# Split-precision expert down projection with staged weight and activation halves, plus reordering in the modulation and output-projection phases

A Trainium2 kernel in raw Bass, reviewed for correctness before it was run.

## The reference

~~~python
import math
import jax, jax.numpy as jnp
from jax import lax
import numpy as np
D_MODEL = 1024
BATCH = 1
SEQ = 1024
DEPTH = 1
GRID_W = 64
CTX_LEN = 256
HEAD_DIM = 64
DIFF_HEADS = 4
DIFF_V_DIM = 2 * HEAD_DIM
GQA_HEADS = 8
GQA_KV_HEADS = 2
MIX_WIDTH = DIFF_HEADS * DIFF_V_DIM + GQA_HEADS * HEAD_DIM
IN_SIZES = (DIFF_HEADS * 2 * HEAD_DIM, DIFF_HEADS * 2 * HEAD_DIM, DIFF_HEADS * DIFF_V_DIM,
            GQA_HEADS * HEAD_DIM, GQA_KV_HEADS * HEAD_DIM, GQA_KV_HEADS * HEAD_DIM)
IN_WIDTH = sum(IN_SIZES)
ROPE_THETA = 10000.0
Q_BLOCK = 128
N_EXPERTS = 64
N_GROUPS = 8
TOPK_GROUPS = 4
TOP_K = 8
EXPERT_DIM = 256
SHARED_DIM = 256
ROUTED_SCALE = 2.5
EXPERT_BLOCK = 256
N_MOD = 6
EPS = 1e-6
kernel_name = "hybrid_diffattn_gqa_moe_dit_block"
def rmsnorm(x, g):
    xf = x.astype(jnp.float32)
    y = xf * lax.rsqrt(jnp.mean(xf * xf, axis=-1, keepdims=True) + EPS)
    return (y * g.astype(jnp.float32)).astype(x.dtype)
def modulate(h, shift, scale):
    return h * (1.0 + scale) + shift
def rope_rotate(x, ang):
    q = ang.shape[-1]
    shape = (1, ang.shape[0]) + (1,) * (x.ndim - 3) + (q,)
    cos = jnp.cos(ang).reshape(shape).astype(x.dtype)
    sin = jnp.sin(ang).reshape(shape).astype(x.dtype)
    a, b = x[..., :q], x[..., q:]
    return jnp.concatenate([a * cos - b * sin, a * sin + b * cos], axis=-1)
def rope_2d(x, ang_row, ang_col):
    half = x.shape[-1] // 2
    return jnp.concatenate([rope_rotate(x[..., :half], ang_row),
                            rope_rotate(x[..., half:], ang_col)], axis=-1)
def attend(q, k, v, scale):
    b, s, hq, d = q.shape
    hk, dv = k.shape[2], v.shape[-1]
    g = hq // hk
    nblk = s // Q_BLOCK
    qb = q.reshape(b, nblk, Q_BLOCK, hk, g, d).swapaxes(0, 1)
    def one_block(qi):
        sc = jnp.einsum("bqhgd,bkhd->bhgqk", qi, k, preferred_element_type=jnp.float32) * scale
        p = jax.nn.softmax(sc, axis=-1).astype(v.dtype)
        return jnp.einsum("bhgqk,bkhe->bqhge", p, v)
    o = lax.map(one_block, qb)
    return o.swapaxes(0, 1).reshape(b, s, hq, dv)
def project(h, w_in, q_g, k_g):
    b, L, _ = h.shape
    p = h @ w_in
    offs = [int(o) for o in np.cumsum(IN_SIZES)[:-1]]
    dq, dk, dv, gq, gk, gv = jnp.split(p, offs, axis=-1)
    dq = dq.reshape(b, L, DIFF_HEADS, 2, HEAD_DIM)
    dk = dk.reshape(b, L, DIFF_HEADS, 2, HEAD_DIM)
    dv = dv.reshape(b, L, DIFF_HEADS, DIFF_V_DIM)
    gq = rmsnorm(gq.reshape(b, L, GQA_HEADS, HEAD_DIM), q_g)
    gk = rmsnorm(gk.reshape(b, L, GQA_KV_HEADS, HEAD_DIM), k_g)
    gv = gv.reshape(b, L, GQA_KV_HEADS, HEAD_DIM)
    return dq, dk, dv, gq, gk, gv
def mix_groups(dq, dk, dv, gq, gk, gv, lam, lam_init, subln_g):
    b, L = dq.shape[:2]
    sc = HEAD_DIM ** -0.5
    o1 = attend(dq[:, :, :, 0], dk[:, :, :, 0], dv, sc)
    o2 = attend(dq[:, :, :, 1], dk[:, :, :, 1], dv, sc)
    o_diff = rmsnorm(o1 - lam.astype(o2.dtype) * o2, subln_g) * (1.0 - lam_init)
    o_gqa = attend(gq, gk, gv, sc)
    return jnp.concatenate([o_diff.reshape(b, L, -1), o_gqa.reshape(b, L, -1)], axis=-1)
def swiglu(h, wg, wu, wd):
    return (jax.nn.silu(h @ wg) * (h @ wu)) @ wd
def moe(h, w_router, router_bias, w_eg, w_eu, w_ed, w_sg, w_su, w_sd):
    t, d = h.shape
    s = jax.nn.sigmoid(jnp.dot(h, w_router, preferred_element_type=jnp.float32))
    s_sel = s + router_bias.astype(jnp.float32)
    grp = s_sel.reshape(t, N_GROUPS, N_EXPERTS // N_GROUPS)
    grp_score = lax.top_k(grp, 2)[0].sum(-1)
    _, top_groups = lax.top_k(grp_score, TOPK_GROUPS)
    group_mask = jnp.any(top_groups[..., None] == jnp.arange(N_GROUPS), axis=1)
    expert_mask = jnp.repeat(group_mask, N_EXPERTS // N_GROUPS, axis=1)
    _, idx = lax.top_k(jnp.where(expert_mask, s_sel, -jnp.inf), TOP_K)
    w = jnp.take_along_axis(s, idx, axis=1)
    w = w / jnp.sum(w, axis=-1, keepdims=True) * ROUTED_SCALE
    n = t * TOP_K
    flat_e = idx.reshape(-1)
    flat_tok = jnp.repeat(jnp.arange(t, dtype=jnp.int32), TOP_K)
    flat_w = w.reshape(-1)
    order = jnp.argsort(flat_e)
    se, stok, sw = flat_e[order], flat_tok[order], flat_w[order]
    counts = jnp.bincount(flat_e, length=N_EXPERTS)
    start = jnp.cumsum(counts) - counts
    padded = (counts + EXPERT_BLOCK - 1) // EXPERT_BLOCK * EXPERT_BLOCK
    block_end = jnp.cumsum(padded)
    pstart = block_end - padded
    dest = pstart[se] + (jnp.arange(n) - start[se])
    n_blocks = (n + EXPERT_BLOCK - 1) // EXPERT_BLOCK + N_EXPERTS
    n_pad = n_blocks * EXPERT_BLOCK
    tok_buf = jnp.full((n_pad,), t, jnp.int32).at[dest].set(stok)
    w_buf = jnp.zeros((n_pad,), jnp.float32).at[dest].set(sw)
    block_expert = jnp.minimum(
        jnp.searchsorted(block_end, jnp.arange(n_blocks) * EXPERT_BLOCK, side="right"), N_EXPERTS - 1)
    h_pad = jnp.concatenate([h, jnp.zeros((1, d), h.dtype)], axis=0)
    def run_block(args):
        tok, wt, e = args
        y = swiglu(h_pad[tok], w_eg[e], w_eu[e], w_ed[e])
        return y * wt[:, None].astype(y.dtype)
    y_blocks = lax.map(run_block, (tok_buf.reshape(n_blocks, EXPERT_BLOCK),
                                   w_buf.reshape(n_blocks, EXPERT_BLOCK), block_expert))
    routed = jax.ops.segment_sum(y_blocks.reshape(n_pad, d), tok_buf, num_segments=t + 1)[:t]
    return routed + swiglu(h, w_sg, w_su, w_sd)
def setup_inputs(seed: int = 0) -> dict:
    key = jax.random.key(seed)
    ks = jax.random.split(key, 32)
    f32 = jnp.float32
    def nrm(k, shape, scale):
        return jax.random.normal(k, shape, f32) * scale
    def gain(k, shape):
        return 1.0 + 0.1 * jax.random.normal(k, shape, f32)
    L, D = DEPTH, D_MODEL
    return {
        "x": nrm(ks[0], (BATCH, SEQ, D), 1.0),
        "c": nrm(ks[1], (BATCH, D), 1.0),
        "ctx": nrm(ks[2], (BATCH, CTX_LEN, D), 1.0),
        "c_ctx": nrm(ks[3], (D,), 1.0),
        "w_mod": nrm(ks[4], (L, D, N_MOD * D), D ** -0.5),
        "b_mod": nrm(ks[5], (L, N_MOD * D), 0.02),
        "g_pre_mix": gain(ks[6], (L, D)),
        "g_post_mix": gain(ks[7], (L, D)),
        "w_in": nrm(ks[8], (L, D, IN_WIDTH), D ** -0.5),
        "q_norm_g": gain(ks[9], (L, HEAD_DIM)),
        "k_norm_g": gain(ks[10], (L, HEAD_DIM)),
        "lambda_q1": nrm(ks[11], (L, HEAD_DIM), 0.1),
        "lambda_k1": nrm(ks[12], (L, HEAD_DIM), 0.1),
        "lambda_q2": nrm(ks[13], (L, HEAD_DIM), 0.1),
        "lambda_k2": nrm(ks[14], (L, HEAD_DIM), 0.1),
        "subln_g": gain(ks[15], (L, DIFF_V_DIM)),
        "w_out": nrm(ks[16], (L, MIX_WIDTH, D), MIX_WIDTH ** -0.5),
        "g_pre_ffn": gain(ks[17], (L, D)),
        "g_post_ffn": gain(ks[18], (L, D)),
        "w_router": nrm(ks[19], (L, D, N_EXPERTS), D ** -0.5),
        "router_bias": nrm(ks[20], (L, N_EXPERTS), 0.01),
        "w_exp_gate": nrm(ks[21], (L, N_EXPERTS, D, EXPERT_DIM), D ** -0.5),
        "w_exp_up": nrm(ks[22], (L, N_EXPERTS, D, EXPERT_DIM), D ** -0.5),
        "w_exp_down": nrm(ks[23], (L, N_EXPERTS, EXPERT_DIM, D), EXPERT_DIM ** -0.5),
        "w_sh_gate": nrm(ks[24], (L, D, SHARED_DIM), D ** -0.5),
        "w_sh_up": nrm(ks[25], (L, D, SHARED_DIM), D ** -0.5),
        "w_sh_down": nrm(ks[26], (L, SHARED_DIM, D), SHARED_DIM ** -0.5),
    }
def reference(x, c, ctx, c_ctx, w_mod, b_mod, g_pre_mix, g_post_mix, w_in, q_norm_g, k_norm_g,
              lambda_q1, lambda_k1, lambda_q2, lambda_k2, subln_g, w_out, g_pre_ffn, g_post_ffn,
              w_router, router_bias, w_exp_gate, w_exp_up, w_exp_down, w_sh_gate, w_sh_up, w_sh_down):
    b, s, d = x.shape
    rows = s // GRID_W
    row_ids = jnp.repeat(jnp.arange(rows), GRID_W).astype(jnp.float32)
    col_ids = jnp.tile(jnp.arange(GRID_W), rows).astype(jnp.float32)
    n_freq = HEAD_DIM // 4
    inv_freq = ROPE_THETA ** (-jnp.arange(n_freq, dtype=jnp.float32) / n_freq)
    ang_row = row_ids[:, None] * inv_freq
    ang_col = col_ids[:, None] * inv_freq
    for l in range(DEPTH):
        lam_init = 0.8 - 0.6 * math.exp(-0.3 * l)
        lam = (jnp.exp(jnp.sum(lambda_q1[l].astype(jnp.float32) * lambda_k1[l].astype(jnp.float32)))
               - jnp.exp(jnp.sum(lambda_q2[l].astype(jnp.float32) * lambda_k2[l].astype(jnp.float32)))
               + lam_init)
        mod = jax.nn.silu(c) @ w_mod[l] + b_mod[l]
        mod_c = jax.nn.silu(c_ctx) @ w_mod[l] + b_mod[l]
        sh1, sc1, gt1, sh2, sc2, gt2 = jnp.split(mod[:, None, :], N_MOD, axis=-1)
        csh1, csc1, cgt1, csh2, csc2, cgt2 = jnp.split(mod_c, N_MOD)
        h = modulate(rmsnorm(x, g_pre_mix[l]), sh1, sc1)
        hc = modulate(rmsnorm(ctx, g_pre_mix[l]), csh1, csc1)
        dq, dk, dv, gq, gk, gv = project(h, w_in[l], q_norm_g[l], k_norm_g[l])
        dqc, dkc, dvc, gqc, gkc, gvc = project(hc, w_in[l], q_norm_g[l], k_norm_g[l])
        dq, dk = rope_2d(dq, ang_row, ang_col), rope_2d(dk, ang_row, ang_col)
        gq, gk = rope_2d(gq, ang_row, ang_col), rope_2d(gk, ang_row, ang_col)
        mixed = mix_groups(dq, jnp.concatenate([dkc, dk], axis=1), jnp.concatenate([dvc, dv], axis=1),
                           gq, jnp.concatenate([gkc, gk], axis=1), jnp.concatenate([gvc, gv], axis=1),
                           lam, lam_init, subln_g[l])
        x = x + gt1 * rmsnorm(mixed @ w_out[l], g_post_mix[l])
        h2 = modulate(rmsnorm(x, g_pre_ffn[l]), sh2, sc2)
        y = moe(h2.reshape(b * s, d), w_router[l], router_bias[l], w_exp_gate[l], w_exp_up[l],
                w_exp_down[l], w_sh_gate[l], w_sh_up[l], w_sh_down[l]).reshape(b, s, d)
        x = x + gt2 * rmsnorm(y, g_post_ffn[l])
        if l + 1 < DEPTH:
            mixed_c = mix_groups(dqc, dkc, dvc, gqc, gkc, gvc, lam, lam_init, subln_g[l])
            ctx = ctx + cgt1 * rmsnorm(mixed_c @ w_out[l], g_post_mix[l])
            h2c = modulate(rmsnorm(ctx, g_pre_ffn[l]), csh2, csc2)
            yc = moe(h2c.reshape(-1, d), w_router[l], router_bias[l], w_exp_gate[l], w_exp_up[l],
                     w_exp_down[l], w_sh_gate[l], w_sh_up[l], w_sh_down[l]).reshape(ctx.shape)
            ctx = ctx + cgt2 * rmsnorm(yc, g_post_ffn[l])
    return x
_drawn_inputs = setup_inputs
def setup_inputs(seed=0):
    import zlib
    import numpy as np
    out = dict(_drawn_inputs(seed))
    spreads = {}
    factors = {}
    for name, (base, spread) in spreads.items():
        noise = np.random.default_rng([zlib.crc32(name.encode()), seed]).standard_normal(out[name].shape)
        drawn = base * np.exp(spread * noise) if base else spread * noise
        out[name] = __import__('jax').numpy.asarray(drawn.astype(out[name].dtype))
    for name, factor in factors.items():
        out[name] = (out[name] * factor).astype(out[name].dtype)
    return out
~~~

## The kernel before

This version passed the check below.

Parts that the change does not touch are left out, as marked.

~~~python
import math
from contextlib import ExitStack
import numpy as np
import concourse.bass as bass
from concourse import mybir
F32 = mybir.dt.float32
F32R = mybir.dt.float32r
BF16 = mybir.dt.bfloat16
I32 = mybir.dt.int32
U32 = mybir.dt.uint32
ALU = mybir.AluOpType
ACT = mybir.ActivationFunctionType
AX = mybir.AxisListType
P = 128
D = 1024
KD = D // P
SEQ, CTX = 1024, 256
NT, NC = SEQ // P, CTX // P
KT_N = NT + NC
KEYS = SEQ + CTX
HD = 64
DH, GH, GKV = 4, 8, 2
NP = 8
NH = 2 * NP
QKW = 1664
NHEADS = QKW // HD
VW = 640
INW = 2304
E, FE = 64, 256
NG, TOPG, TOPK = 8, 4, 8
GRID_W = 64
ROUTED_SCALE = 2.5
LAM_INIT = 0.8 - 0.6 * math.exp(-0.3 * 0)
EPS = 1e-6
BIG = 1e30
DIFF_V = 2 * HD
NBLK = SEQ * TOPK // P + E
WS = 4
NPC = 6
SCALE = HD ** -0.5
class Build:
    def __init__(self, nc):
        self.nc = nc
    def sb(self, st, name, shape, dt=F32):
        return st.enter_context(self.nc.sbuf_tensor(name, shape, dt))
    def pb(self, st, name, shape, dt=F32):
        return st.enter_context(self.nc.psum_tensor(name, shape, dt))
    def sem(self, st, name):
        return st.enter_context(self.nc.semaphore(name))
# ... lines 50 to 62 left out
def modulation(b, a, ident, rows1, rows, nlam, mhalf, w_in, s_win, mod_d):
    nc = b.nc
    SL, SW = 4, 256
    NS = 6 * D // SW
    with ExitStack() as ph:
# ... lines 68 to 91 left out
        NSMALL = 1 + 1 + 4 + 4
        EARLY = 2 * D // SW // SL
        WT = 4
# ... lines 95 to 99 left out
        def _(sp):
            sp.dma_start(cs[:, 0, :], a["c"].rearrange("o (p k) -> (o p) k", k=KD)).then_inc(s_c, 16)
            sp.dma_start(cs[:, 1, :], a["c_ctx"].rearrange("(p k) -> p k", k=KD)).then_inc(s_c, 16)
            wm = a["w_mod"][0].rearrange("(p k) n -> p k n", k=KD)
            for u in range(SL):
# ... lines 105 to 107 left out
                    sp.wait_ge(s_prod, i * SL + (u - SL + 1))
                    sp.dma_start(ring[:, u], wm[:, :, ds(i * (SL * SW) + u * SW, SW)]).then_inc(s_slab[u], 16)
                    if with_w_in and u % (SL * WT // KD) == 1:
                        k = i * (KD // WT) + (u // (SL * WT // KD) - KD // WT)
                        sp.dma_start(w_in[:, ds(k, 1)].rearrange("p o n -> p (o n)"),
                                     a["w_in"][0, ds(k * P, P), :]).then_inc(s_win, 16)
            with sp.Fori(1, WT + 1) as i:
                turn(i, True)
            with sp.Fori(WT + 1, NS // SL) as i:
                turn(i, False)
        @block.scalar
        def _(act):
            act.dma_start(ident[:], a["k_ident"]).then_inc(s_small, 16)
            act.dma_start(brow[:], a["b_mod"].broadcast_to([2, 6 * D])).then_inc(s_small, 16)
            for j, g in enumerate(("g_pre_mix", "g_post_mix", "g_pre_ffn", "g_post_ffn")):
                act.dma_start(grow[:, j], a[g].broadcast_to([2, D])).then_inc(s_small, 16)
            for j, v in enumerate(("lambda_q1", "lambda_k1", "lambda_q2", "lambda_k2")):
                act.dma_start(lamv[:, j], a[v].broadcast_to([P, HD])).then_inc(s_small, 16)
            act.wait_ge(s_c, 32)
            act.activation(sg[:], cs[:], ACT.Exp, scale=-1.0).then_inc(s_exp, 1)
            act.wait_ge(s_lam, 1)
            act.activation(lamt[:, 2:4], lamt[:, 0:2], ACT.Exp).then_inc(s_exp, 1)
            act.wait_ge(s_rows, 1)
            act.dma_start(mod_d[:, 0:2], mrow[:, 0:2]).then_inc(s_stored, 16)
            act.wait_ge(s_stored, 16)
            spread(act, mod_d, rows1, [(0, 1), (0, 0), (1, 1), (1, 0)], s_rows1)
            act.wait_ge(s_rows, 2)
            act.dma_start(mod_d[:, 2:6], mrow[:, 2:6]).then_inc(s_stored, 16)
            act.wait_ge(s_stored, 32)
            act.wait_ge(s_rows1, 4 * 16)
        @block.vector
        def _(dve):
            step = chain(dve, s_dve)
            dve.wait_ge(s_c, 32)
            dve.wait_ge(s_exp, 1)
            step(nc.vector.tensor_scalar_add(sg[:], sg[:], 1.0))
            step(nc.vector.reciprocal(sg[:], sg[:]))
            nc.vector.tensor_tensor(silu[:].rearrange("p k c -> p c k"), sg[:], cs[:], ALU.mult).then_inc(s_silu, 1)
            dve.wait_ge(s_small, NSMALL * 16)
            step(nc.vector.tensor_tensor(lamj[:, 0], lamv[:, 0], lamv[:, 1], ALU.mult))
            step(nc.vector.tensor_tensor(lamj[:, 1], lamv[:, 2], lamv[:, 3], ALU.mult))
            nc.vector.tensor_reduce(lamt[:, 0:2], lamj[:], AX.X, ALU.add).then_inc(s_lam, 1)
            dve.wait_ge(s_exp, 2)
            step(nc.vector.tensor_tensor(lamt[:, 4:5], lamt[:, 3:4], lamt[:, 2:3], ALU.subtract))
            step(nc.vector.tensor_scalar_add(nlam[:], lamt[:, 4:5], -LAM_INIT))
# ... lines 153 to 179 left out
def projections(b, a, ident, rows, later_rows, s_rows2, mod_d, mhalf, w_in, s_win, vv, qT_d, kT_d):
    nc = b.nc
    TURNS = KT_N // 2
    with ExitStack() as ph:
# ... lines 184 to 216 left out
        CH = [(1024, 512, [(0, 512, "v", 0)]), (512, 512, [(0, 512, "qk", 1024)]),
              (2048, 256, [(0, 128, "qk", 1536), (128, 128, "v", 512)]),
              (0, 512, [(0, 512, "qk", 0)]), (1536, 512, [(0, 512, "gq", 512)])]
        HG, QG = (0, 6), (2, 8)
        NGR = 12
# ... lines 222 to 225 left out
        QKG = [([1024 + j * P for j in range(4)], "k", 0), ([1536], "k", 4),
# ... lines 227 to 229 left out
        def _(sp):
# ... lines 231 to 236 left out
            def store(i, u):
                sp.wait_ge(s_Te, first_qk(i, u) + 4)
                for h in range(2):
                    sp.dma_start(qT_d[ds(i * 2 + u, 1), :, :, h].rearrange("o p j n -> (o p) j n"),
                                 qTs[h * HD:(h + 1) * HD]).then_inc(s_qd, 16)
            def turn(i, first=False):
                for u in range(2):
                    sp.wait_ge(s_T, i * NGR + (HG[u] + 2))
# ... lines 245 to 262 left out
        def _(act):
            def square(i, u):
                act.wait_ge(s_x[u], i * 16 + 16)
                if not (isinstance(i, int) and i + u == 0):
                    act.wait_ge(s_sq, i * 2 + u)
                act.activation(junk[:], xt[u][:], ACT.Square, scale=D ** -0.5, accum_out=ssq[:, u, 0:1]).then_inc(s_sq, 1)
            def out_h(i, u):
                for g in range(2):
                    act.wait_ge(s_T, i * NGR + (HG[u] + g + 1))
                    act.activation(hT[u][:, 4 * g:4 * g + 4], psT[:, (HG[u] + g) % 3].rearrange("p (k n) -> p k n", k=4),
                                   ACT.Copy).then_inc(s_Te, 5 if isinstance(i, int) and i == 0 and g == 1 else 1)
            def out_chunk(i, u, c):
                if skipped(i, c):
# ... lines 276 to 291 left out
                ins.then_inc(s_che, 3 if skipped(i, 3) and c == 2 else 1)
            def out_qk(i, u, first=False):
                for g, (cols, kind, at) in enumerate(QKG):
                    n = g + (4 * u if isinstance(i, int) and i == TURNS - 1 else QG[u])
# ... lines 296 to 300 left out
                    else:
                        dst = qTs[:, at:at + 4]
                        if at == 0 and (u == 1 or not first):
                            act.wait_ge(s_qd, i * 64 + 32 * u)
                    act.activation(dst, src, ACT.Copy).then_inc(s_Te, 1)
            def turn(i, first=False, second=False, last=False):
                for u in range(2):
                    out_h(i, u)
# ... lines 309 to 326 left out
        def _(pool):
            def rstd_h(i, u, own):
                pool.wait_ge(s_sq, i * 2 + (u + 1))
                nc.gpsimd.tensor_tensor(ssq[:, u, 1:2], ssq[:, u, 0:1], mhalf[:, 16:17], ALU.add).then_inc(s_pool, 1)
                pool.wait_ge(s_pool, own)
                nc.gpsimd.tensor_tensor(ssq[:, u, 1:2], ssq[:, u, 1:2], mhalf[:, 0:1], ALU.pow).then_inc(s_rh, 1)
            def rstd_heads(i, u, own):
                pool.wait_ge(s_hv, i * 2 + (u + 1))
                nc.gpsimd.tensor_tensor(hss[:, 16:26], hss[:, 0:10], mhalf[:, 16:26], ALU.add).then_inc(s_pool, 1)
                pool.wait_ge(s_pool, own)
                nc.gpsimd.tensor_tensor(hss[:, 16:26], hss[:, 16:26], mhalf[:, 0:10], ALU.pow).then_inc(s_rr, 1)
            def turn(i, last):
                rstd_heads(i, 0, i * 4 + 3)
# ... lines 340 to 349 left out
        def _(dve):
            HEAD, STEPS = 3, 2 * (1 + 6 + 1)
# ... lines 352 to 357 left out
            def rotary(step, u, i):
# ... lines 359 to 367 left out
                for at, nh, gain, hs in normed:
                    X = qk[:, at:at + nh * HD].rearrange("p (h d) -> p h d", d=HD)
                    J = t2[:, at:at + nh * HD].rearrange("p (h d) -> p h d", d=HD)
# ... lines 371 to 376 left out
                for at, nh, gain, hs in normed:
                    X = qk[:, at:at + nh * HD].rearrange("p (h d) -> p h d", d=HD)
# ... lines 379 to 412 left out
        def _(pe):
# ... lines 414 to 437 left out
            def t_qk(i, u):
                pe.wait_ge(s_rope, i * 2 + (u + 1))
                for g, (cols, _, _) in enumerate(QKG):
# ... lines 441 to 444 left out
                    last.then_inc(s_T, 1)
            def turn(i, first=False):
                for u in range(2):
                    t_h(i, u)
# ... lines 449 to 457 left out
def attention(b, a, ident, nlam, mhalf, vv, qT_d, kT_d, o_d):
    nc = b.nc
    NKH = 10
    KORDER = [8, 9, 0, 1, 2, 3, 4, 5, 6, 7]
    NAD = 4
    CW = [(0, 512), (512, 512), (1024, 256)]
    def pair(k):
        return (k // 2 + DH) % NP
    with ExitStack() as ph:
# ... lines 467 to 512 left out
        HALF = NP // 2
        def k_slot(n):
            return ks[:, (n - 4) % 3] if n >= 4 else (pr if n < 2 else pT[:].rearrange("p a t n -> p a (t n)"))[:, n % 2]
        def q_high(act, t, h):
            act.wait_ge(s_q[h], t * 32 + 32)
            act.activation(q2[:, h], qd[:, h], ACT.Copy).then_inc(s_qh[h], 1)
        def q_low(dve, t, h):
            dve.wait_ge(s_qh[h], t + 1)
            nc.vector.tensor_tensor(q2[HD:P, h], qd[HD:P, h], q2[HD:P, h].bitcast(F32), ALU.subtract).then_inc(s_ql[h], 1)
        @block.sync
        def _(sp):
            sp.dma_start(sg[:], a["subln_g"].broadcast_to([P, DIFF_V])).then_inc(s_g, 16)
            def load_q(tile, h):
                for r in range(2):
# ... lines 527 to 550 left out
        def _(pool):
            pool.sem_inc(s_obfree, 1)
            for n in range(NAD, NKH):
                hd = KORDER[n]
                pool.wait_ge(s_ks[n - NAD], 32)
                nc.gpsimd.tensor_copy(kh[:, hd], k_slot(n)).then_inc(s_kph, 1)
                pool.wait_ge(s_kph, n - NAD + 1)
                nc.gpsimd.tensor_tensor(kl[:, hd], k_slot(n), kh[:, hd].bitcast(F32), ALU.subtract).then_inc(s_kpl, 1)
            with pool.Fori(0, NT) as i:
                for p in range(DH):
                    pool.wait_ge(s_ov, i * DH + (p + 1))
                    nc.gpsimd.tensor_tensor(rs[:, 5:6], rs[:, 3:4], mhalf[:, 0:1], ALU.pow).then_inc(s_or, 1)
                pool.wait_ge(s_ob, i * DH + DH)
                pool.wait_ge(s_of, i * NH + (NH + 2))
# ... lines 565 to 569 left out
        def _(act):
            act.sem_inc(s_exp, 3)
            for n in range(NAD):
                act.wait_ge(s_ka[n], 32)
                act.activation(kh[:, KORDER[n]], k_slot(n), ACT.Copy).then_inc(s_kh, 1)
                if n == 0:
                    q_high(act, 0, 0)
            def exps(i, k):
                act.wait_ge(s_nb, i * NH + (k + 1))
                for j, (o, w) in enumerate(CW):
                    act.activation(pr[:, k % 2, o:o + w], psS[:, j, 0:w], ACT.Exp, bias=nb[:, k % 4:k % 4 + 1],
                                   scale=SCALE, accum_out=sm[:, k % 4, j:j + 1]).then_inc(s_exp, 1)
            exps(0, 0)
            with act.Fori(0, NT) as i:
                for k in range(NH):
                    for j in (0, 2):
                        o, w = CW[j]
                        act.wait_ge(s_tp, i * C3 + (3 * k + j + 1))
                        act.activation(pT[:, k % 2, o // P:(o + w) // P], psP[:, j, 0:w].rearrange("p (t n) -> p t n", n=P),
                                       ACT.Copy).then_inc(s_pta, 1)
                    exps(i, k + 1)
                    if k == 2:
# ... lines 592 to 596 left out
        def _(dve):
# ... lines 598 to 601 left out
            for n in range(NAD):
                hd = KORDER[n]
                dve.wait_ge(s_kh, n + 1)
                nc.vector.tensor_tensor(kl[:, hd], k_slot(n), kh[:, hd].bitcast(F32), ALU.subtract).then_inc(s_kl, 1)
                if n == 0:
                    q_low(dve, 0, 0)
            STEPS = NH * 3 + DH * (2 + 3) + GH * 2
# ... lines 609 to 660 left out
        def _(pe):
            def qk_(i, k):
# ... lines 663 to 672 left out
                for j, (o, w) in enumerate(CW):
                    pe.wait_ge(s_exp, i * C3 + (3 * k + j + 1))
                    for part in (kh, kl):
                        last = nc.tensor.matmul(psS[:, j, 0:w], q2[:, (k // 8) % 2, at:at + P], part[:, hd, o:o + w],
# ... lines 677 to 693 left out
            with pe.Fori(0, NT) as i:
                for k in range(NH):
                    qk_(i, k + 1)
                    for j, (o, w) in enumerate(CW):
                        pe.wait_ge(s_exp, i * C3 + (3 * k + j + 4))
                        if k >= 1:
                            if j == 1:
# ... lines 701 to 709 left out
def output_and_router(b, a, ident, rows, s_rows2, mhalf, x1, entry, mask, before, part, count, o_d, h2_d, y_d):
    nc = b.nc
    TURNS = NT // 2
    with ExitStack() as ph:
# ... lines 714 to 739 left out
        S = {n: b.sem(ph, "r_" + n) for n in (
# ... lines 741 to 746 left out
        GR = 10
        GO, GHT, GA = (0, 2), (4, 6), (8, 9)
        NW = 5
# ... lines 750 to 765 left out
        def _(pool):
            with pool.Fori(0, TURNS) as i:
                for u in range(2):
                    m = ms[:, u]
                    pool.wait_ge(S["sqP"], i * 4 + (2 * u + 2))
                    nc.gpsimd.tensor_tensor(m[:, 2:3], m[:, 0:1], m[:, 1:2], ALU.add).then_inc(S["pool"], 1)
                    pool.wait_ge(S["pool"], i * 6 + (3 * u + 1))
                    nc.gpsimd.tensor_tensor(m[:, 3:4], m[:, 2:3], mhalf[:, 16:17], ALU.add).then_inc(S["pool"], 1)
                    pool.wait_ge(S["pool"], i * 6 + (3 * u + 2))
                    nc.gpsimd.tensor_tensor(m[:, 4:5], m[:, 3:4], mhalf[:, 0:1], ALU.pow).then_inc(S["rs1"], 1)
                    pool.wait_ge(S["sqX"], i * 2 + (u + 1))
                    nc.gpsimd.tensor_tensor(m[:, 6:7], m[:, 5:6], mhalf[:, 16:17], ALU.add).then_inc(S["pool"], 1)
                    pool.wait_ge(S["pool"], i * 6 + (3 * u + 3))
                    nc.gpsimd.tensor_tensor(m[:, 7:8], m[:, 6:7], mhalf[:, 0:1], ALU.pow).then_inc(S["rs2"], 1)
                    pool.wait_ge(S["h2"], i * 2 + (u + 1))
                    pool.sem_inc(S["carry"], 1)
                    pool.dma_start(h2_d[ds(i * (2 * P) + u * P, P), :], h2[u][:]).then_inc(S["h2_stored"], 16)
                for u in range(2):
                    pool.wait_ge(S["yout"], i * 2 + (u + 3))
                    pool.sem_inc(S["carry"], 1)
                    pool.dma_start(y_d[ds(i * (2 * P) + u * P, P), :], yb[u][:]).then_inc(S["y_stored"], 16)
                pool.wait_ge(S["h2_stored"], i * 32 + 32)
                pool.wait_ge(S["y_stored"], i * 32 + 32)
                pool.sem_inc(S["hold"], 1)
        @block.scalar
        def _(act):
# ... lines 792 to 802 left out
            with act.Fori(0, TURNS) as i:
                def out_T(dst, n, w=4):
                    act.wait_ge(S["T"], i * GR + (n + 1))
                    act.activation(dst, psT[:, n % 2, 0:w * P].rearrange("p (k n) -> p k n", n=P), ACT.Copy).then_inc(S["Te"], 1)
                def squares(u):
                    for h in range(2):
# ... lines 809 to 813 left out
                    act.activation(junk[:], x1[:, ds(i * 2 + u, 1)].rearrange("p o n -> p (o n)"), ACT.Square,
                                   scale=D ** -0.5, accum_out=ms[:, u, 5:6]).then_inc(S["sqX"], 1)
                    act.wait_ge(S["sqX"], i * 2 + (u + 1))
                def exps(u):
                    act.wait_ge(S["logit"], i * 2 + (u + 1))
                    act.activation(sc[:, u], psR[:, 0:E], ACT.Exp, scale=-1.0).then_inc(S["expR"], 1)
                    act.wait_ge(S["gu"], i * 2 + (u + 1))
                    act.activation(ga[u][:], psG[:, 0:FE], ACT.Exp, scale=-1.0).then_inc(S["expG"], 1)
                def y_out(u):
                    for h in range(2):
# ... lines 824 to 843 left out
        def _(dve):
            STEPS = 2 * (2 + 3 + 23)
# ... lines 846 to 849 left out
            with dve.Fori(0, TURNS) as i:
                step = chain(dve, S["dve"], i * STEPS)
                def residual(u):
                    X = x1[:, ds(i * 2 + u, 1)].rearrange("p o n -> p (o n)")
                    dve.wait_ge(s_xr[u], i * 16 + 16)
                    dve.wait_ge(S["rs1"], i * 2 + (u + 1))
                    Y = psY[:, 2 * u:2 * u + 2].rearrange("p b n -> p (b n)")
# ... lines 857 to 871 left out
                def route(u):
# ... lines 873 to 897 left out
                    M = mask[:, ds(i * 2 + u, 1)].rearrange("p o e -> p (o e)")
# ... lines 899 to 903 left out
                    EN = entry[:, ds(i * 2 + u, 1)].rearrange("p o e c -> p (o e) c")
# ... lines 905 to 916 left out
                assert step.n[0] == STEPS, step.n[0]
        @block.tensor
        def _(pe):
            with pe.Fori(0, TURNS) as i:
                def free(n):
                    pe.wait_ge(S["Te"], i * GR + (n + 1))
                def t8(src, n0):
                    for g in range(2):
                        free(n0 + g)
                        for k in range(4):
                            c = (4 * g + k) * P
                            last = nc.tensor.transpose(psT[:, (n0 + g) % 2, k * P:(k + 1) * P], src[:, c:c + P], ident[:])
                        last.then_inc(S["T"], 1)
                for u in range(2):
                    pe.wait_ge(s_o[u], i * 16 + 16)
                    t8(ot[u], GO[u])
                    pe.wait_ge(S["Te"], i * GR + (GO[u] + 4))
                    pe.wait_ge(S["yout"], i * 2 + (u + 1))
                    for h in range(2):
                        pe.wait_ge(s_wo[h], 16)
                        for k in range(KD):
                            last = nc.tensor.matmul(psY[:, 2 * u + h], oT[u][:, k], w_o[:, k, h * 512:(h + 1) * 512],
                                                    start=(k == 0), stop=(k == KD - 1))
                        last.then_inc(S["proj"], 1)
                pe.wait_ge(S["weights"], NW * 16)
                for u in range(2):
                    pe.wait_ge(S["h2"], i * 2 + (u + 1))
                    t8(h2[u], GHT[u])
                    pe.wait_ge(S["Te"], i * GR + (GHT[u] + 4))
                    pe.wait_ge(S["expR"], i * 2 + (u + 1))
                    for k in range(KD):
                        last = nc.tensor.matmul(psR[:, 0:E], hT[u][:, k], w_r[:, k], start=(k == 0), stop=(k == KD - 1))
                    last.then_inc(S["logit"], 1)
                    pe.wait_ge(S["act"], i * 2 + (u + 1))
# ... lines 951 to 965 left out
def routing_tables(b, ident, before, part, entry, mask, rank, tab):
    nc = b.nc
    with ExitStack() as ph:
# ... lines 969 to 1039 left out
        def _(pe):
# ... lines 1041 to 1049 left out
            for c in range(6):
                last = nc.tensor.matmul(pt[0:1, c // 3, (c % 3) * P:(c % 3 + 1) * P], cl[:, c:c + 1], ident[:],
                                        start=True, stop=True)
            last.then_inc(s_row, 1)
def experts(b, a, ident, part, count, entry, rank, tab, h2_d, y_d):
    nc = b.nc
    RING = 8
    with ExitStack() as ph:
        wgu = b.sb(ph, "w_gate_up", [P, WS, KD, 2 * FE])
        wdn = b.sb(ph, "w_down", [P, WS, 2, D])
        oh = b.sb(ph, "one_hot", [P, NT, P], BF16)
        xg = [b.sb(ph, f"gathered{u}", [P, D]) for u in range(2)]
        hT = b.sb(ph, "gatheredT", [P, KD, P])
        ga = b.sb(ph, "e_gate_a", [P, FE])
        gb = b.sb(ph, "e_gate_b", [P, FE])
        aT = b.sb(ph, "e_act_T", [P, 2, P])
        yb = [b.sb(ph, f"e_y{u}", [P, D]) for u in range(2)]
        pc = b.sb(ph, "e_pieces", [P, 8])
        tk = b.sb(ph, "e_token", [P, 4])
        wr = b.sb(ph, "e_weight_ring", [P, RING])
        sr = b.sb(ph, "e_target_ring", [P, RING])
        wn = b.sb(ph, "e_weight", [P, 2])
        zero = b.sb(ph, "e_zero", [P, D])
        ti = [b.sb(ph, f"e_gather_index{u}", [P, 1], U32) for u in range(2)]
        si = [b.sb(ph, f"e_target_index{u}", [P, 1], U32) for u in range(2)]
        psX = b.pb(ph, "ps_x", [P, 2, 512])
        psG = b.pb(ph, "ps_gu", [P, 512])
        psA = b.pb(ph, "ps_a", [P, 512])
        psY = b.pb(ph, "ps_ye", [P, 2, 512])
        psI = b.pb(ph, "ps_i", [P, 512])
        S = {n: b.sem(ph, "e_" + n) for n in (
            "oh", "pieces", "piecesout", "tok", "xT", "hT", "gu", "exp", "act", "aTp",
            "aT", "dn", "y0", "y1", "target", "scat", "scatok", "landed", "dve", "carry", "zeroed")}
        s_gather = [b.sem(ph, f"e_gathered{u}") for u in range(2)]
        s_w = [b.sem(ph, f"e_weights_loaded{u}") for u in range(WS)]
        block = ph.enter_context(nc.Block())
        def read(eng, c, at, hi):
            return eng.value_load(tab[0:1, c, ds(at, 1)], min_val=0, max_val=hi)
        def blocks(eng, body):
            turns = eng.value_load(tab[0:1, 5, 2:3], min_val=1, max_val=NBLK // 2)
            with eng.Fori(0, turns) as i:
                for u in range(2):
                    body(i, i * 2 + u, u)
            return turns
        @block.sync
        def _(sp):
            loaded = sp.value_load(tab[0:1, 5, 1:2], min_val=1, max_val=E)
            def load(n, u):
                e = read(sp, 3, n, E - 1)
                sp.dma_start(wgu[:, u, :, 0:FE], a["w_exp_gate"][0, ds(e, 1)].rearrange("o (p k) n -> (o p) k n", k=KD)).then_inc(s_w[u], 16)
                sp.dma_start(wgu[:, u, :, FE:], a["w_exp_up"][0, ds(e, 1)].rearrange("o (p k) n -> (o p) k n", k=KD)).then_inc(s_w[u], 16)
                sp.dma_start(wdn[:, u], a["w_exp_down"][0, ds(e, 1)].rearrange("o (k p) n -> p (o k) n", p=P)).then_inc(s_w[u], 16)
            load(0, 0)
            sp.wait_ge(s_gather[1], 16)
            with sp.Fori(0, E // WS) as i:
                for u in range(WS):
                    n = i * WS + (u + 1)
                    with sp.If(n < loaded):
                        done = read(sp, 4, n, NBLK)
                        sp.wait_ge(S["dn"], done * 2 + 1)
                        load(n, (u + 1) % WS)
                        sp.wait_ge(s_w[u], i * 48 + 48)
                        sp.sem_inc(S["landed"], 1)
            for u in range(WS):
                with sp.If(((loaded + (WS - 1)) & (WS - 1)) == u):
                    sp.wait_ge(s_w[u], ((loaded + (WS - 1)) // WS) * 48)
                    sp.sem_inc(S["landed"], 1)
        @block.gpsimd
        def _(pool):
            def gather(n, u, first=False):
                pool.wait_ge(S["tok"], n + 1)
                if not first:
                    pool.wait_ge(S["xT"], n * 2 - 2)
                pool.sem_inc(S["carry"], 1)
                pool.indirect_dma_start(xg[u][:], None, h2_d, bass.IndirectOffsetOnAxis(ap=ti[u][:, 0:1], axis=0),
                                        bounds_check=SEQ - 1).then_inc(s_gather[u], 16)
            def body(i, n, u):
                gather(n + 3, 1 - u)
                pool.wait_ge(S["scat"], n * 16 + 16)
                pool.sem_inc(S["scatok"], 1)
                pool.wait_ge(S["y0"], n + 2)
                pool.wait_ge(S["y1"], n + 2)
                pool.sem_inc(S["carry"], 1)
                pool.indirect_dma_start(y_d, bass.IndirectOffsetOnAxis(ap=si[u][:, 0:1], axis=0), yb[u][:], None,
                                        bounds_check=SEQ + P - 1, compute_op=ALU.add).then_inc(S["scat"], 16)
            nc.gpsimd.memset(zero[:], 0.0).then_inc(S["zeroed"], 1)
            pool.wait_ge(S["zeroed"], 1)
            pool.dma_start(y_d[SEQ:SEQ + P, :], zero[:]).then_inc(S["scat"], 16)
            pool.sem_inc(S["scatok"], 1)
            gather(0, 0, True)
            gather(1, 1, True)
            gather(2, 0)
            turns = blocks(pool, body)
            pool.wait_ge(s_gather[0], turns * 16 + 32)
            pool.wait_ge(s_gather[1], turns * 16 + 16)
            pool.wait_ge(S["scat"], turns * 32 + 16)
        @block.scalar
        def _(act):
            def out_x(n):
                for g in range(2):
                    act.wait_ge(S["xT"], n * 2 + (g + 1))
                    act.activation(hT[:, 4 * g:4 * g + 4], psX[:, g].rearrange("p (k n) -> p k n", n=P), ACT.Copy).then_inc(S["hT"], 1)
            def out_exp(n):
                act.wait_ge(S["gu"], n + 1)
                act.activation(ga[:], psG[:, 0:FE], ACT.Exp, scale=-1.0).then_inc(S["exp"], 1)
            def out_a(n):
                act.wait_ge(S["aTp"], n + 1)
                act.activation(aT[:], psA[:, 0:2 * P].rearrange("p (k n) -> p k n", n=P), ACT.Copy).then_inc(S["aT"], 1)
            def body(i, n, u):
                out_exp(n + 1)
                out_x(n + 2)
                act.wait_ge(S["target"], n + 1)
                act.wait_ge(S["dn"], n * 2 + 2)
                act.activation(yb[u][:, 0:512], psY[:, 0], ACT.Copy, scale=wn[:, u:u + 1]).then_inc(S["y0"], 1)
                out_a(n + 1)
            act.sem_inc(S["y0"], 1)
            out_x(0)
            out_exp(0)
            out_x(1)
            out_a(0)
            blocks(act, body)
        @block.vector
        def _(dve):
            HEAD, STEPS = 1 + 4 * 6 + 3, 3 + 6 + 1
            dve.sem_inc(S["y1"], 1)
            first = chain(dve, S["dve"])
            first(nc.vector.tensor_scalar_add(part[:, 1:2], part[:, 0:1], float(SEQ)))
            def one_hot(n, head=False):
                e = read(dve, 0, n, E - 1)
                j = read(dve, 1, n, 8)
                if not head:
                    dve.wait_ge(S["pieces"], n)
                nc.vector.tensor_tensor(oh[:], count[:, ds(j * P, P)].unsqueeze(1).broadcast_to([P, NT, P]),
                                        rank[:, :, ds(e, 1)].broadcast_to([P, NT, P]), ALU.is_equal).then_inc(S["oh"], 1)
            def indices(n, turn, u, step, head=False):
# ... lines 1185 to 1188 left out
                W, T = wr[:, ds(at, 1)], sr[:, ds(at, 1)]
# ... lines 1190 to 1192 left out
                step(nc.vector.tensor_tensor(T, tk[:, 0:1], tk[:, 1:2], ALU.add))
                step(nc.vector.tensor_tensor(tk[:, 2:3], pc[:, 2:3], pc[:, 3:4], ALU.add))
                step(nc.vector.tensor_tensor(W, tk[:, 2:3], pc[:, 4:5], ALU.add))
                if not head:
                    dve.wait_ge(s_gather[u], turn * 16)
                nc.vector.tensor_copy(ti[u][:], tk[:, 0:1]).then_inc(S["tok"], 1)
            def gate(n, step):
                dve.wait_ge(S["exp"], n + 1)
                step(nc.vector.tensor_scalar_add(gb[:], ga[:], 1.0))
                step(nc.vector.reciprocal(gb[:], gb[:]))
                step(nc.vector.tensor_tensor(gb[:], gb[:], psG[:, 0:FE], ALU.mult))
                nc.vector.tensor_tensor(ga[:], gb[:], psG[:, FE:2 * FE], ALU.mult).then_inc(S["act"], 1)
            def body(i, n, u):
                step = chain(dve, S["dve"], n * STEPS + HEAD)
                dve.wait_ge(S["scatok"], n + 1)
                step(nc.vector.tensor_copy(wn[:, u:u + 1], wr[:, ds(n & (RING - 1), 1)]))
                nc.vector.tensor_copy(si[u][:], sr[:, ds(n & (RING - 1), 1)]).then_inc(S["target"], 1)
                gate(n + 1, step)
                dve.wait_ge(S["dn"], n * 2 + 3)
                nc.vector.tensor_scalar_mul(yb[u][:, 512:1024], psY[:, 1], wn[:, u:u + 1]).then_inc(S["y1"], 1)
                indices(n + 4, i + 2, u, step)
                one_hot(n + 5)
                assert step.n[0] == STEPS
            one_hot(0, True)
            indices(0, 0, 0, first, True)
            one_hot(1)
            indices(1, 0, 1, first, True)
            one_hot(2)
            indices(2, 1, 0, first)
            one_hot(3)
            gate(0, first)
            indices(3, 1, 1, first)
            one_hot(4)
            assert first.n[0] == HEAD
            blocks(dve, body)
        @block.tensor
        def _(pe):
            def pieces(n, head=False):
                e = read(pe, 0, n, E - 1)
                pe.wait_ge(S["oh"], n + 1)
                if not head:
                    pe.wait_ge(S["piecesout"], n)
                for t in range(NT):
                    last = nc.tensor.matmul(psI[:, 0:NPC], oh[:, t], entry[:, t, ds(e, 1)].rearrange("p o c -> p (o c)"),
                                            start=(t == 0), stop=(t == NT - 1))
                last.then_inc(S["pieces"], 1)
            def t_x(turn, u):
                pe.wait_ge(s_gather[u], turn * 16 + 16)
                for g in range(2):
                    for k in range(4):
                        c = (4 * g + k) * P
                        last = nc.tensor.transpose(psX[:, g, k * P:(k + 1) * P], xg[u][:, c:c + P], ident[:])
                    last.then_inc(S["xT"], 1)
            def gate_up(n, q):
                pe.wait_ge(S["landed"], q + 1)
                pe.wait_ge(S["hT"], n * 2 + 2)
                for k in range(KD):
                    last = nc.tensor.matmul(psG[:], hT[:, k], wgu[:, ds(q & (WS - 1), 1), k].rearrange("p o n -> p (o n)"),
                                            start=(k == 0), stop=(k == KD - 1))
                last.then_inc(S["gu"], 1)
            def down(n):
                q = read(pe, 2, n, E - 1)
                pe.wait_ge(S["aT"], n + 1)
                pe.wait_ge(S["y0"], n + 1)
                pe.wait_ge(S["y1"], n + 1)
                for h in range(2):
                    for k in range(2):
                        last = nc.tensor.matmul(psY[:, h], aT[:, k], wdn[:, ds(q & (WS - 1), 1), k, h * 512:(h + 1) * 512].rearrange("p o n -> p (o n)"),
                                                start=(k == 0), stop=(k == 1))
                    last.then_inc(S["dn"], 1)
            def t_a(n):
                pe.wait_ge(S["act"], n + 1)
                for k in range(2):
                    last = nc.tensor.transpose(psA[:, k * P:(k + 1) * P], ga[:, k * P:(k + 1) * P], ident[:])
                last.then_inc(S["aTp"], 1)
            def body(i, n, u):
                q = read(pe, 2, n + 1, E - 1)
                t_a(n)
                gate_up(n + 1, q)
                t_x(i + 1, u)
                down(n)
                pieces(n + 4)
            pe.sem_inc(S["dn"], 1)
            pieces(0, True)
            pieces(1)
            t_x(0, 0)
# ... lines 1279 to 1283 left out
            t_a(turns * 2)
def final(b, a, rows, mhalf, x1, y_d, out):
    nc = b.nc
    with ExitStack() as ph:
# ... lines 1288 to 1299 left out
        def _(sp):
            for t in range(NT):
                sp.dma_start(yt[:, t], y_d[t * P:(t + 1) * P, :]).then_inc(s_y[t], 16)
            for t in range(NT):
                sp.wait_ge(s_o, t + 1)
# ... lines 1305 to 1307 left out
        def _(act):
            for t in range(NT):
                act.wait_ge(s_y[t], 16)
                if t >= 2:
                    act.wait_ge(s_sq, t - 1)
                act.activation(junk[:, t % 2], yt[:, t], ACT.Square, scale=D ** -0.5, accum_out=ms[:, 0, t:t + 1]).then_inc(s_sq, 1)
        @block.gpsimd
        def _(pool):
            for t in range(NT):
                pool.wait_ge(s_sq, t + 1)
                nc.gpsimd.tensor_tensor(ms[:, 1, t:t + 1], ms[:, 0, t:t + 1], mhalf[:, 16:17], ALU.add).then_inc(s_pool, 1)
                pool.wait_ge(s_pool, t + 1)
                nc.gpsimd.tensor_tensor(ms[:, 2, t:t + 1], ms[:, 1, t:t + 1], mhalf[:, 0:1], ALU.pow).then_inc(s_rs, 1)
        @block.vector
        def _(dve):
# ... lines 1323 to 1329 left out
def program(nc, a, out):
    b = Build(nc)
    qT_d = nc.dram_tensor("qT_scratch", [KT_N, HD, NP, 2, P], F32).ap()
    kT_d = nc.dram_tensor("kT_scratch", [5, P, KEYS], F32).ap()
    mod_d = nc.dram_tensor("mod_scratch", [2, 6, D], F32).ap()
    o_d = nc.dram_tensor("o_scratch", [SEQ, D], F32).ap()
    h2_d = nc.dram_tensor("h2_scratch", [SEQ, D], F32).ap()
    y_d = nc.dram_tensor("y_scratch", [SEQ + P, D], F32).ap()
    with ExitStack() as top:
# ... lines 1339 to 1344 left out
        with ExitStack() as kv:
            with ExitStack() as ph:
                w_in = ph.enter_context(nc.sbuf_tensor("w_in_sb", [P, KD, INW], F32, side="right"))
                rows1 = ph.enter_context(nc.sbuf_tensor("first_norm_rows", [P, 4, D], F32, side="right"))
# ... lines 1349 to 1364 left out
def rope_table():
# ... lines 1366 to 1368 left out
    col = np.tile(np.arange(GRID_W), SEQ // GRID_W).astype(np.float32)[:, None] * inv
# ... lines 1370 to 1374 left out
def kernel(**inputs):
# ... lines 1376 to 1387 left out
    for name, v in host.items():
        v = np.ascontiguousarray(v)
        arrays[f"in_{name}"] = v
        a[name] = nc.dram_tensor(f"in_{name}", v.shape, mybir.dt.from_np(v.dtype), kind="ExternalInput").ap()
    out = nc.dram_tensor("out", (1, SEQ, D), F32, kind="ExternalOutput").ap()
# ... lines 1393 to 1396 left out
~~~

## The change

The expert down projection moves from plain fp32 matmuls to three float32r products: high by high, high by low and low by high. ScalarE rounds the down weights and the transposed activations to high parts, and VectorE subtracts to get the low parts. To make room, the zero tile is dropped and one of the scatter buffers supplies the zeros. ScalarE also starts its first exponential ahead of its small loads, and TensorE transposes both attention tiles of a turn before projecting either, so that evacuation overlaps with work.

~~~diff
--- before.py
+++ after.py
@@ -116,16 +116,16 @@
             with sp.Fori(WT + 1, NS // SL) as i:
                 turn(i, False)
         @block.scalar
         def _(act):
+            act.wait_ge(s_c, 32)
+            act.activation(sg[:], cs[:], ACT.Exp, scale=-1.0).then_inc(s_exp, 1)
             act.dma_start(ident[:], a["k_ident"]).then_inc(s_small, 16)
             act.dma_start(brow[:], a["b_mod"].broadcast_to([2, 6 * D])).then_inc(s_small, 16)
             for j, g in enumerate(("g_pre_mix", "g_post_mix", "g_pre_ffn", "g_post_ffn")):
                 act.dma_start(grow[:, j], a[g].broadcast_to([2, D])).then_inc(s_small, 16)
             for j, v in enumerate(("lambda_q1", "lambda_k1", "lambda_q2", "lambda_k2")):
                 act.dma_start(lamv[:, j], a[v].broadcast_to([P, HD])).then_inc(s_small, 16)
-            act.wait_ge(s_c, 32)
-            act.activation(sg[:], cs[:], ACT.Exp, scale=-1.0).then_inc(s_exp, 1)
             act.wait_ge(s_lam, 1)
             act.activation(lamt[:, 2:4], lamt[:, 0:2], ACT.Exp).then_inc(s_exp, 1)
             act.wait_ge(s_rows, 1)
             act.dma_start(mod_d[:, 0:2], mrow[:, 0:2]).then_inc(s_stored, 16)
@@ -929,8 +929,9 @@
                         last.then_inc(S["T"], 1)
                 for u in range(2):
                     pe.wait_ge(s_o[u], i * 16 + 16)
                     t8(ot[u], GO[u])
+                for u in range(2):
                     pe.wait_ge(S["Te"], i * GR + (GO[u] + 4))
                     pe.wait_ge(S["yout"], i * 2 + (u + 1))
                     for h in range(2):
                         pe.wait_ge(s_wo[h], 16)
@@ -1061,16 +1062,18 @@
         xg = [b.sb(ph, f"gathered{u}", [P, D]) for u in range(2)]
         hT = b.sb(ph, "gatheredT", [P, KD, P])
         ga = b.sb(ph, "e_gate_a", [P, FE])
         gb = b.sb(ph, "e_gate_b", [P, FE])
-        aT = b.sb(ph, "e_act_T", [P, 2, P])
+        aH = b.sb(ph, "e_actT_high", [P, 2, P], F32R)
+        aL = b.sb(ph, "e_actT_low", [P, 2, P], F32R)
+        dh = b.sb(ph, "w_down_high", [P, 2, D], F32R)
+        dl = b.sb(ph, "w_down_low", [P, 2, D], F32R)
         yb = [b.sb(ph, f"e_y{u}", [P, D]) for u in range(2)]
         pc = b.sb(ph, "e_pieces", [P, 8])
         tk = b.sb(ph, "e_token", [P, 4])
         wr = b.sb(ph, "e_weight_ring", [P, RING])
         sr = b.sb(ph, "e_target_ring", [P, RING])
         wn = b.sb(ph, "e_weight", [P, 2])
-        zero = b.sb(ph, "e_zero", [P, D])
         ti = [b.sb(ph, f"e_gather_index{u}", [P, 1], U32) for u in range(2)]
         si = [b.sb(ph, f"e_target_index{u}", [P, 1], U32) for u in range(2)]
         psX = b.pb(ph, "ps_x", [P, 2, 512])
         psG = b.pb(ph, "ps_gu", [P, 512])
@@ -1078,9 +1081,9 @@
         psY = b.pb(ph, "ps_ye", [P, 2, 512])
         psI = b.pb(ph, "ps_i", [P, 512])
         S = {n: b.sem(ph, "e_" + n) for n in (
             "oh", "pieces", "piecesout", "tok", "xT", "hT", "gu", "exp", "act", "aTp",
-            "aT", "dn", "y0", "y1", "target", "scat", "scatok", "landed", "dve", "carry", "zeroed")}
+            "aH", "aL", "dh", "dl", "dn", "y0", "y1", "target", "scat", "scatok", "landed", "dve", "carry", "zeroed")}
         s_gather = [b.sem(ph, f"e_gathered{u}") for u in range(2)]
         s_w = [b.sem(ph, f"e_weights_loaded{u}") for u in range(WS)]
         block = ph.enter_context(nc.Block())
         def read(eng, c, at, hi):
@@ -1131,11 +1134,11 @@
                 pool.wait_ge(S["y1"], n + 2)
                 pool.sem_inc(S["carry"], 1)
                 pool.indirect_dma_start(y_d, bass.IndirectOffsetOnAxis(ap=si[u][:, 0:1], axis=0), yb[u][:], None,
                                         bounds_check=SEQ + P - 1, compute_op=ALU.add).then_inc(S["scat"], 16)
-            nc.gpsimd.memset(zero[:], 0.0).then_inc(S["zeroed"], 1)
+            nc.gpsimd.memset(yb[1][:], 0.0).then_inc(S["zeroed"], 1)
             pool.wait_ge(S["zeroed"], 1)
-            pool.dma_start(y_d[SEQ:SEQ + P, :], zero[:]).then_inc(S["scat"], 16)
+            pool.dma_start(y_d[SEQ:SEQ + P, :], yb[1][:]).then_inc(S["scat"], 16)
             pool.sem_inc(S["scatok"], 1)
             gather(0, 0, True)
             gather(1, 1, True)
             gather(2, 0)
@@ -1153,20 +1156,28 @@
                 act.wait_ge(S["gu"], n + 1)
                 act.activation(ga[:], psG[:, 0:FE], ACT.Exp, scale=-1.0).then_inc(S["exp"], 1)
             def out_a(n):
                 act.wait_ge(S["aTp"], n + 1)
-                act.activation(aT[:], psA[:, 0:2 * P].rearrange("p (k n) -> p k n", n=P), ACT.Copy).then_inc(S["aT"], 1)
+                act.activation(aH[:], psA[:, 0:2 * P].rearrange("p (k n) -> p k n", n=P), ACT.Copy).then_inc(S["aH"], 1)
+            def down_high(n, head=False):
+                q = read(act, 2, n, E - 1)
+                act.wait_ge(S["landed"], q + 1)
+                if not head:
+                    act.wait_ge(S["dn"], n * 2 + 1)
+                act.activation(dh[:], wdn[:, ds(q & (WS - 1), 1)].rearrange("p o k n -> p (o k) n"), ACT.Copy).then_inc(S["dh"], 1)
             def body(i, n, u):
                 out_exp(n + 1)
                 out_x(n + 2)
                 act.wait_ge(S["target"], n + 1)
                 act.wait_ge(S["dn"], n * 2 + 2)
                 act.activation(yb[u][:, 0:512], psY[:, 0], ACT.Copy, scale=wn[:, u:u + 1]).then_inc(S["y0"], 1)
+                down_high(n + 1)
                 out_a(n + 1)
             act.sem_inc(S["y0"], 1)
             out_x(0)
             out_exp(0)
             out_x(1)
+            down_high(0, True)
             out_a(0)
             blocks(act, body)
         @block.vector
         def _(dve):
@@ -1201,8 +1212,17 @@
                 step(nc.vector.tensor_scalar_add(gb[:], ga[:], 1.0))
                 step(nc.vector.reciprocal(gb[:], gb[:]))
                 step(nc.vector.tensor_tensor(gb[:], gb[:], psG[:, 0:FE], ALU.mult))
                 nc.vector.tensor_tensor(ga[:], gb[:], psG[:, FE:2 * FE], ALU.mult).then_inc(S["act"], 1)
+            def down_low(n):
+                dve.wait_ge(S["dh"], n + 1)
+                q = read(dve, 2, n, E - 1)
+                nc.vector.tensor_tensor(dl[:], wdn[:, ds(q & (WS - 1), 1)].rearrange("p o k n -> p (o k) n"),
+                                        dh[:].bitcast(F32), ALU.subtract).then_inc(S["dl"], 1)
+            def act_low(n):
+                dve.wait_ge(S["aH"], n + 1)
+                nc.vector.tensor_tensor(aL[:], psA[:, 0:2 * P].rearrange("p (k n) -> p k n", n=P),
+                                        aH[:].bitcast(F32), ALU.subtract).then_inc(S["aL"], 1)
             def body(i, n, u):
                 step = chain(dve, S["dve"], n * STEPS + HEAD)
                 dve.wait_ge(S["scatok"], n + 1)
                 step(nc.vector.tensor_copy(wn[:, u:u + 1], wr[:, ds(n & (RING - 1), 1)]))
@@ -1210,9 +1230,11 @@
                 gate(n + 1, step)
                 dve.wait_ge(S["dn"], n * 2 + 3)
                 nc.vector.tensor_scalar_mul(yb[u][:, 512:1024], psY[:, 1], wn[:, u:u + 1]).then_inc(S["y1"], 1)
                 indices(n + 4, i + 2, u, step)
+                down_low(n + 1)
                 one_hot(n + 5)
+                act_low(n + 1)
                 assert step.n[0] == STEPS
             one_hot(0, True)
             indices(0, 0, 0, first, True)
             one_hot(1)
@@ -1222,8 +1244,10 @@
             one_hot(3)
             gate(0, first)
             indices(3, 1, 1, first)
             one_hot(4)
+            down_low(0)
+            act_low(0)
             assert first.n[0] == HEAD
             blocks(dve, body)
         @block.tensor
         def _(pe):
@@ -1250,16 +1274,17 @@
                     last = nc.tensor.matmul(psG[:], hT[:, k], wgu[:, ds(q & (WS - 1), 1), k].rearrange("p o n -> p (o n)"),
                                             start=(k == 0), stop=(k == KD - 1))
                 last.then_inc(S["gu"], 1)
             def down(n):
-                q = read(pe, 2, n, E - 1)
-                pe.wait_ge(S["aT"], n + 1)
+                pe.wait_ge(S["aL"], n + 1)
+                pe.wait_ge(S["dl"], n + 1)
                 pe.wait_ge(S["y0"], n + 1)
                 pe.wait_ge(S["y1"], n + 1)
                 for h in range(2):
-                    for k in range(2):
-                        last = nc.tensor.matmul(psY[:, h], aT[:, k], wdn[:, ds(q & (WS - 1), 1), k, h * 512:(h + 1) * 512].rearrange("p o n -> p (o n)"),
-                                                start=(k == 0), stop=(k == 1))
+                    for j, (A, W) in enumerate(((aH, dh), (aH, dl), (aL, dh))):
+                        for k in range(2):
+                            last = nc.tensor.matmul(psY[:, h], A[:, k], W[:, k, h * 512:(h + 1) * 512],
+                                                    start=(j + k == 0), stop=(j + k == 3))
                     last.then_inc(S["dn"], 1)
             def t_a(n):
                 pe.wait_ge(S["act"], n + 1)
                 for k in range(2):
~~~

## The check

The check is the build for the chip, then a run in the instruction-level simulator with its race detector on. The run must end, and the outputs must be finite and agree with the reference within bounds. The ways it can end:

A. it passes
B. a data race: two accesses to the same memory (SBUF, PSUM or DRAM) that nothing orders, a PSUM bank conflict among them
C. a semaphore race: a wait that different increments can meet, or an increment or clear that is not ordered with a wait and can change what the wait sees
D. deadlock or hang: instructions wait on each other for ever, whether the build finds the cycle, the simulator stops, or the run times out
E. NaN or inf turns up in an output or on the way
F. wrong values: finite, but they differ from the reference by more than the check allows
G. a read of memory that was never written or still holds another tile's data, or an access out of bounds
H. the build refuses the kernel: no space, an operand or instruction that the hardware rules do not allow, or a check of the builder such as low-precision accumulation
I. the chip stops the program with an error

## The review, before the run

**SBUF space (least trusted).** `dh` and `dl` add 16 KiB per partition and `aH`/`aL` take 2 KiB; `aT` (1 KiB) and `zero` (4 KiB) go, so the net is +13 KiB. The expert tiles come to about 138 KiB: 64 `wgu`, 32 `wdn`, 16 halves, 8 `xg`, 8 `yb`, about 10 for the rest. The outer tiles are declared in omitted lines. From their uses, `x1` is 32, `rows` probably 16, `entry` about 6, and `count`, `rank`, `tab`, `mask` about 11. The total is 204 to 206 KiB against roughly 208 usable (the Trainium skill, "SBUF — State Buffer"). It fits, narrowly.

**`yb[1]` as the zero source.** The first `scatok` credit is given before the zero DMA lands, but it only admits block 0, which writes `yb[0]`. Block 1 needs `scatok` >= 2. Pool gives that after `pool.wait_ge(S["scat"], n * 16 + 16)` with n = 0, which is the zero DMA's completion. VectorE waits for it directly and ScalarE through `target`. Safe.

**`dh`, `dl`.** After `down(n)`, `dn` is 1 + 2(n+1) = 2n+3. `down_high(n+1)` waits for `(n+1)*2+1`, the same number, so both halves of `down(n)` have read `dh`. `down(n)` itself waited for `dl` n+1, so VectorE's read of `dh` is over too. `dl` is rewritten only after `dh` n+2. Safe.

**`aH`, `aL`, `psA`.** `out_a(n+1)` waits for `aTp` n+2. `t_a(n+1)` is issued after `down(n)` on TensorE, so the old halves are no longer in use. `t_a(n+1)` overwrites `psA` after `down(n)` waited for `aL` n+1, which closes VectorE's new PSUM read. ScalarE and VectorE read that bank in turn, ordered by `aH`. No bank conflict.

**`wdn` slot reuse.** The readers are now ScalarE and VectorE, while SP still waits only on `dn` before `load`. `down(done-1)` waited for `dl` = `done`, and that subtraction waited for `dh`, so both reads precede the overwrite. First reads are covered by `landed` on ScalarE and through `dh` on VectorE.

**Deadlock.** VectorE's body n-1 ends in `act_low(n)`, which needs `out_a(n)`, hence `t_a(n)` in TensorE's body n. That needs `gate(n)`, earlier in the same VectorE body, and `pieces(n+3)`, whose `one_hot(n+3)` is also earlier. `one_hot(n+4)` stands before `act_low(n)`, so the later `pieces(n+4)` has its input. `down_high(n+1)` needs `landed` for q(n+1), which `gate_up(n+1)` already needed before `out_exp(n+1)`. In the head, `down_high(0, True)` follows `out_x(1)`, and TensorE's prologue does not depend on VectorE past `one_hot(4)`. The last `act_low` is fed by the closing `t_a(turns*2)`. No cycle.

**Accumulation flags.** `start=(j + k == 0)` is true only at (0,0) and `stop=(j + k == 3)` only at (2,1). Six matmuls form one group per bank, and `dn` still rises twice per block.

**Legality and numerics.** Copy to F32R followed by a subtract against `.bitcast(F32)` is the pattern attention already uses. `act_low` has one PSUM input. The omitted `aL` by `dl` term is second order. `read(act, 2, n+1)` touches the same table entries that TensorE reads. The added sequencer values are few.

**Output projection order.** The waits imply two starting `Te` credits. `t8(ot[1], 2)` needs `Te` >= 3 and then 4, so only groups 0 and 1 must be evacuated. `proj` for u = 0 needs the same 4. Whether ScalarE evacuates groups 2 and 3 before or after `squares(0)`, nothing cycles. Group numbering is unchanged. The omitted `ot[1]` load would have to depend on the first projection to break this, which is unlikely.

**Modulation.** The exponential needs only `s_c` from SP; the small loads merely start later. `s_exp` and `s_small` totals are unchanged.

Chances: A 86, B 3, C 1, D 3, E 1, F 1, G 1, H 4, I 0.

Forecast: A

## The result

The version passed the check.

## Why

**High weights `dh`.** ScalarE writes them, VectorE reads them for the subtraction, and TensorE reads them in two of the three products. `act.wait_ge(S["dn"], n * 2 + 1)` guards the rewrite. `dn` starts at 1 and rises by 2 per block, so for block n this value is met only when both halves of `down(n-1)` are done. That `down` had waited for `dl` at n, so VectorE's read was over too. A wait for `n * 2` would have been met after the first half, and ScalarE could have overwritten `dh` while TensorE still read it.

**Weight slots in `wdn`.** The readers are now ScalarE and VectorE, yet SP still waits only on `dn`. This holds because the order is transitive: `down` waits for `pe.wait_ge(S["dl"], n + 1)`, and that subtraction waited for `dh`. Both reads come before the `dn` increments that let SP reload the slot.

**The bank of `psA`.** VectorE now reads it after ScalarE. `dve.wait_ge(S["aH"], n + 1)` puts the two in turn. `down(n)` waits for `aL` and stands before `t_a(n+1)` in TensorE's program, so the next transpose cannot land during the read.

**Zeros from `yb[1]`.** The first `scatok` credit is given before the zero DMA has finished, and it admits block 0, which writes `yb[0]`. Block 1 needs the second credit, which follows `pool.wait_ge(S["scat"], n * 16 + 16)` with n = 0, met by the zero DMA itself.

**Accumulation.** `start=(j + k == 0)` holds at (0,0) only, so all six matmuls of a half add into one group. Keeping the old `start=(k == 0)` would have restarted the sum at each product and left only the last one, which is grossly wrong.

**Order on VectorE.** `act_low(n+1)` needs `t_a(n+1)`, which needs `act` from `gate(n+1)`. The gate stands earlier in the same body. With the two exchanged, VectorE would have waited for a transpose that itself waited for VectorE.

**Output projection.** The second `t8` waits for `Te` at 3 and 4, and the projection of u = 0 for 4. Given the two starting credits that the waits imply, those values need only the evacuation of the first tile's groups, so these waits add no cycle when the transposes move forward.

**Space.** The listed tiles add 18 KiB per partition and drop 5, a net 13 KiB. The pass shows that this fits; the remaining margin is not shown.

**Not settled.** The slips above are not run. No run isolates one of the three edits, and no timing or size of numerical error is shown. The pass says that the dropped low-by-low product stays within the bounds, not by how much. The order in which ScalarE evacuates in the output phase, the load of `ot[1]`, and the index steps left out above, are supported only by the pass as a whole.

## On a chip

The pass leaves open how float32r copies and products round on silicon, and so how large the error of the three-product sum is there; nothing shown measures it. It also leaves open whether the rearrangement is faster, since no timing is shown.

## The review in hindsight

The forecast was right. The deciding step was to follow each new reader back to a wait: `dn` "is 1 + 2(n+1) = 2n+3", the same number that `down_high(n+1)` waits for, and then to see that `down` had itself waited for `dl`. That one chain closes the reuse of `dh`, `dl` and the `wdn` slots, although SP's wait was not touched by the change.

The check of `yb[1]` was also done with the right question. It noticed that the first credit comes before the DMA has landed, and showed that this credit reaches only `yb[0]`.

The space estimate of "204 to 206" KiB rests on outer tiles whose declarations are left out, as the review said. The pass confirms that the tiles fit, not the figure. The expert tiles alone do add up to about 138 KiB from the printed lines.

## What to carry to other kernels

When a buffer gains new readers but the wait of its refiller stays as it was, follow the chain from each new reader to the semaphore that the refiller waits on, and count the values for a general block. When a scratch tile is replaced by a working buffer, find each engine's first write to that buffer and show that its credit comes after the borrowed use has ended. When one product becomes several that add into one PSUM bank, list the loop indices at which the start flag is true: on trn2 a matmul with a second start in the group overwrites the sum so far instead of adding to it.
